# A change to a kernel

A Trainium2 kernel in Tile for eight cores. Each change is traced through the code before it is run; then its result is given, and at the end why.

## The inputs

From the reference program:

~~~python
D_MODEL = 1024
BATCH = 1
SEQ = 512
DEPTH = 2
CHUNK = 64
Q_BLOCK = 128
HEAD_DIM = 64
ROPE_THETA = 10000.0
NORM_EPS = 1e-6
SB_HEADS = 8
SB_WIDTH = SB_HEADS * HEAD_DIM
SW_HEADS = 8
SW_KV_HEADS = 2
SW_WINDOW = 128
SW_WINDOW_CHUNKS = SW_WINDOW // CHUNK
SW_WIDTH = SW_HEADS * HEAD_DIM
SW_KV_WIDTH = SW_KV_HEADS * HEAD_DIM
DF_HEADS = 4
DF_WIDTH = DF_HEADS * 2 * HEAD_DIM
N_BRANCH = 3
IN_SPLIT_WIDTHS = (SB_WIDTH, SB_WIDTH, SB_WIDTH, SB_WIDTH,
                   SW_WIDTH, SW_KV_WIDTH, SW_KV_WIDTH, SW_WIDTH,
                   DF_WIDTH, DF_WIDTH, DF_WIDTH, DF_WIDTH,
                   N_BRANCH * D_MODEL)
IN_WIDTH = sum(IN_SPLIT_WIDTHS)
kernel_name = "hybrid_stickbreak_swa_sink_diffattn_adaln"
_drawn_inputs = setup_float32
def setup_float32(seed: int = 0) -> dict:
    key = jax.random.key(0)
    ks = jax.random.split(key, 20)
    def nrm(k, shape, std):
        return jax.random.normal(k, shape, jnp.float32) * std
    return {
        "x": nrm(ks[0], (BATCH, SEQ, D_MODEL), 1.0),
        "c": nrm(ks[1], (BATCH, D_MODEL), 1.0),
        "norm_gain": 1.0 + nrm(ks[2], (DEPTH, D_MODEL), 0.01),
        "w_ada": nrm(ks[3], (DEPTH, D_MODEL, 3 * D_MODEL), 0.5 * D_MODEL ** -0.5),
        "b_ada": nrm(ks[4], (DEPTH, 3 * D_MODEL), 0.02),
        "w_in": nrm(ks[5], (DEPTH, D_MODEL, IN_WIDTH), D_MODEL ** -0.5),
        "sinks": nrm(ks[6], (DEPTH, SW_HEADS), 0.5),
        "lambda_q1": nrm(ks[7], (DEPTH, HEAD_DIM), 0.1),
        "lambda_k1": nrm(ks[8], (DEPTH, HEAD_DIM), 0.1),
        "lambda_q2": nrm(ks[9], (DEPTH, HEAD_DIM), 0.1),
        "lambda_k2": nrm(ks[10], (DEPTH, HEAD_DIM), 0.1),
        "df_subln_gain": 1.0 + nrm(ks[11], (DEPTH, 2 * HEAD_DIM), 0.01),
        "w_sb_out": nrm(ks[12], (DEPTH, SB_WIDTH, D_MODEL), SB_WIDTH ** -0.5),
        "w_sw_out": nrm(ks[13], (DEPTH, SW_WIDTH, D_MODEL), SW_WIDTH ** -0.5),
        "w_df_out": nrm(ks[14], (DEPTH, DF_WIDTH, D_MODEL), DF_WIDTH ** -0.5),
        "w_out": nrm(ks[15], (DEPTH, D_MODEL, D_MODEL), D_MODEL ** -0.5),
        "final_gain": 1.0 + nrm(ks[16], (D_MODEL,), 0.01),
    }
def setup_float32(seed=0):
    import zlib
    import numpy as np
    out = dict(_drawn_inputs(seed))
    spreads = {}
    factors = {'norm_gain': 8.0,
     'b_ada': 3.63,
     'sinks': 8.0,
     'lambda_q1': 8.0,
     'lambda_k1': 8.0,
     'lambda_q2': 8.0,
     'lambda_k2': 8.0,
     'df_subln_gain': 8.0,
     'final_gain': 5.725}
    for name, (base, spread) in spreads.items():
        noise = np.random.default_rng([zlib.crc32(name.encode()), seed]).standard_normal(out[name].shape)
        drawn = base * np.exp(spread * noise) if base else spread * noise
        out[name] = __import__('jax').numpy.asarray(drawn.astype(out[name].dtype))
    for name, factor in factors.items():
        out[name] = (out[name] * factor).astype(out[name].dtype)
    return out
def setup_inputs():
    return {k: jnp.asarray(v).astype(jnp.bfloat16) for k, v in setup_float32(0).items()}
~~~

## The kernel

This version passes the check below.

~~~python
import math
import numpy as np
import ml_dtypes
from concourse import mybir, bass
AF = mybir.ActivationFunctionType
ALU = mybir.AluOpType
AX = mybir.AxisListType
BF = mybir.dt.bfloat16
F32 = mybir.dt.float32
FH = mybir.dt.float16
NEG = -1.0e30
EPS = 1e-6
SYNC = mybir.DependencyInfo(mybir.DependencyClass.Sync, mybir.DependencyReason.DATA)
def input_shard_spec():
    a = ("core_a", "core_b", "hbm")
    return {"w_ada": (None, None, a), "b_ada": (None, a)}
def _tables():
    d = np.arange(32, dtype=np.float32)
    inv = (1.0 / (np.float32(10000.0) ** (d * 2 / 64))).astype(np.float32)
    ang = np.arange(512, dtype=np.float32)[None, :] * inv[:, None]
    cos = np.tile(np.cos(ang), (4, 1))
    sin = np.tile(np.sin(ang), (4, 1))
    rope = np.concatenate([cos, sin], axis=1)
    ident = np.eye(128, dtype=np.float32)
    prot = np.zeros((128, 128), np.float32)
    for g in range(2):
        for m in range(64):
            if m < 32:
                prot[g * 64 + m + 32, g * 64 + m] = -1.0
            else:
                prot[g * 64 + m - 32, g * 64 + m] = 1.0
    k = np.arange(128)
    ntri = -(k[:, None] > k[None, :]).astype(np.float32)
    nones = -np.ones((128, 128), np.float32)
    sbm = np.where(k[:, None] >= k[None, :], NEG, 0.0).astype(np.float32)
    mq = np.zeros((128, 128), np.float32)
    for g in range(2):
        mq[g * 64 + 0, 0:64] = 1.0
        mq[g * 64 + 1, 64:128] = 1.0
    mk = np.zeros((2, 2, 768), np.float32)
    for par in range(2):
        for c in range(2):
            mk[par, c, 128 * par + 64 * (c + 1):256] = NEG
            mk[par, c, 256 + 128 * (3 - par) + 64 * (c + 1):] = NEG
    mk = mk.reshape(4, 768)
    bf = ml_dtypes.bfloat16
    pair = np.zeros((128, 128), np.float32)
    for i in range(128):
        pair[i, i % 32::32] = 1.0
    consts = np.concatenate([ident, prot, pair, ntri, nones, sbm, mq, -ident], axis=1)
    return rope.astype(np.float32), consts.astype(bf), mk.astype(bf)
def kernel(tc, ins, outs):
    nc = tc.nc
    V, S, G, T, SP = nc.vector, nc.scalar, nc.gpsimd, nc.tensor, nc.sync
    out = outs[0]
    pid = nc.partition_id()
    par = pid % 2
    head = pid // 2
    kvh = pid // 4
    rope_np, consts_np, mk_np = _tables()
    rope_d = nc.inline_tensor(rope_np, name="rope_c")
    consts_d = nc.inline_tensor(consts_np, name="consts_c")
    mk_d = nc.inline_tensor(mk_np, name="mk_c")
    x_in = ins["x"]
    w_in = ins["w_in"]
    import contextlib
    with contextlib.ExitStack() as es:
        P1 = es.enter_context(tc.sbuf_pool(name="p1", bufs=1))
        WK = es.enter_context(tc.sbuf_pool(name="wk", bufs=1))
        PS = es.enter_context(tc.psum_pool(name="ps", bufs=1))
        def t1(name, shape, dt=FH):
            return P1.tile(shape, dt, name=name, tag=name)
        def wk(name, shape, dt=FH, bufs=1, tag=None):
            return WK.tile(shape, dt, name=name, tag=tag or name, bufs=bufs)
        def bank(kind, bufs, dt=F32, cols=512):
            return PS.tile([128, cols], dt, name=kind, tag=kind, bufs=bufs)
        def pj(dt=F32, cols=512):
            return bank("pj", 5, dt, cols)
        def sb():
            return bank("sb", 3)
        def sc(dt=F32, cols=512):
            return bank("pj", 5, dt, cols)
        recent = []
        def load(dst, src, after=None, depth=None):
            d = SP.dma_start(out=dst, in_=src)
            if after is not None:
                tc.add_manual_dep(d.ins, after.ins.name, SYNC, reason="load order")
            if depth is not None and len(recent) >= depth:
                tc.add_manual_dep(d.ins, recent[-depth].ins.name, SYNC, reason="load depth")
            recent.append(d)
            return d
        rows = t1("rows", [128, 128], BF)
        cons = t1("cons", [128, 1024], BF)
        idh = t1("idh", [128, 128])
        ident = cons[:, 0:128]
        proth = cons[:, 128:256]
        ntri = cons[:, 384:512]
        nones = cons[:, 512:640]
        sbm = cons[:, 640:768]
        mq = cons[:, 768:896]
        nident = cons[:, 896:1024]
        wada = [t1(f"wada{l}", [128, 8, 384], BF) for l in range(2)]
        W3 = [t1(f"w3_{l}", [128, 8, 3, 2, 64], BF) for l in range(2)]
        WV = [t1(f"wv_{l}", [128, 8, 256], BF) for l in range(2)]
        WD = [t1(f"wd_{l}", [128, 8, 3, 128], BF) for l in range(2)]
        WM = [t1(f"wm_{l}", [128, 8, 3, 128], BF) for l in range(2)]
        WSS = [t1(f"wss_{l}", [128, 8, 128], BF) for l in range(2)]
        WDF = [t1(f"wdf_{l}", [128, 4, 128], BF) for l in range(2)]
        WO = [P1.tile([128, 8, 1024], BF, name=f"wo_{l}", tag="wo") for l in range(2)]
        xall = WO[0][:, 0:4, :]
        f32c = t1("f32c", [128, 384], F32)
        idf = f32c[:, 0:128]
        prot = f32c[:, 128:256]
        pair = f32c[:, 256:384]
        rope = t1("rope", [128, 2, 512], F32)
        mk = t1("mk", [128, 768], BF)
        lamv = t1("lamv", [128, 4, 2, 64], BF)
        snk = t1("snk", [128, 2, 8], BF)
        dgn = t1("dgn", [128, 2], BF)
        xown_b = t1("xown_b", [128, 2, 256], BF)
        fg = t1("fg", [128, 256], BF)
        modr = [t1(f"modr{l}", [128, 8, 3], F32) for l in range(2)]
        hnr = t1("hnr", [128, 8, 8, 64])
        hnl = t1("hnl", [128, 8, 8, 64])
        yr = t1("yr", [128, 8, 512])
        dr = t1("dr", [128, 8, 256])
        mr = [t1(f"mr{u}", [128, 8, 32]) for u in range(2)]
        hflat = hnr[:].rearrange("p r t c -> p (r t c)")
        hsplit = hflat.rearrange("p (u r f) -> p u r f", u=2, r=8)
        h1 = hflat.rearrange("p (u r t i) -> p u r t i", u=2, r=8, t=8)
        outr = hsplit.bitcast(BF)
        recvs = modr + [hnr, yr, dr] + mr
        cc = es.enter_context(tc.collective(
            replica_groups=[list(range(8))], shared_outs=[t[:] for t in recvs], sems=16))
        sems = iter(cc.sems)
        def bcast(dst, src):
            s = next(sems)
            inc = cc.remote_dma_broadcast_einops(dst, src, remote_sem=s, repeat="R p f -> S p R f")
            cc.wait_inc(s, inc, acquire=[dst])
        def a2a(dst, src):
            s = next(sems)
            inc = cc.remote_dma_broadcast_einops(dst, src, remote_sem=s, rearrange="R p S f -> S p R f")
            cc.wait_inc(s, inc, acquire=[dst])
        def load_ada(l, **kw):
            load(wada[l][:], ins["w_ada"][l].rearrange("(k p) f -> p k f", p=128), **kw)
        def win(l, dst, off, base, n, **kw):
            load(dst, w_in[l].rearrange("(k p) f -> p k f", p=128)[:, :, bass.ds(off + base, n)], **kw)
        def load_qk(l, n=4, **kw):
            win(l, W3[l][:, :, 0, 0, :], pid * 64, 0, 64, **kw)
            win(l, W3[l][:, :, 0, 1, :], pid * 64, 512, 64, **kw)
            win(l, WD[l][:, :, 1, :], head * 128, 3840, 128, **kw)
            if n == 4:
                load_dq(l, **kw)
        def load_dq(l, **kw):
            win(l, WD[l][:, :, 0, :], head * 128, 3328, 128, **kw)
        def load_rest(l, **kw):
            win(l, W3[l][:, :, 1, 0, :], pid * 64, 2048, 64, **kw)
            win(l, W3[l][:, :, 1, 1, :], kvh * 64, 2560, 64, **kw)
            win(l, WV[l][:, :, 0:64], pid * 64, 1024, 64, **kw)
            win(l, WV[l][:, :, 64:128], kvh * 64, 2688, 64, **kw)
            win(l, WV[l][:, :, 128:256], head * 128, 4352, 128, **kw)
            win(l, W3[l][:, :, 2, 0, :], pid * 64, 1536, 64, **kw)
            win(l, W3[l][:, :, 2, 1, :], pid * 64, 2816, 64, **kw)
            win(l, WD[l][:, :, 2, :], head * 128, 4864, 128, **kw)
        def load_wm(l, **kw):
            for b in (2, 0, 1):
                win(l, WM[l][:, :, b, :], pid * 128, 5376 + b * 1024, 128, **kw)
                kw.pop("after", None)
        def load_branch(l, **kw):
            cols = bass.ds(pid * 128, 128)
            load(WDF[l][:], ins["w_df_out"][l].rearrange("(r p) f -> p r f", p=128)[:, :, cols], **kw)
            load(WSS[l][0:64], ins["w_sb_out"][l].rearrange("(r p) f -> p r f", p=64)[:, :, cols], **kw)
            load(WSS[l][64:128], ins["w_sw_out"][l].rearrange("(r p) f -> p r f", p=64)[:, :, cols], **kw)
        def load_wo(l, **kw):
            for k in range(4):
                load(WO[l][:, 2 * k:2 * k + 2],
                     ins["w_out"][l, 256 * k:256 * k + 256].rearrange("(r p) f -> p r f", p=128), **kw)
        G.memset(rows[:], 0.0)
        load(rows[0:8], ins["c"][0].rearrange("(k p) -> k p", p=128))
        load(cons[:, 0:128], consts_d[:, 0:128])
        load(rows[32:38], ins["b_ada"].rearrange("l (j p) -> (l j) p", p=128))
        load(rows[64:80], ins["norm_gain"].rearrange("l (t p) -> (l t) p", p=128))
        xv = x_in[0].rearrange("(b p) f -> p b f", p=128)
        for b in range(4):
            load(xall[:, b], xv[:, b])
        load_ada(0)
        load_qk(0, n=3)
        G.tensor_copy(idh[:], ident)
        mhalf = t1("mhalf", [128, 4], F32)
        G.memset(mhalf[:], -0.5)
        qks = t1("qks", [128, 1], F32)
        G.memset(qks[0:64], 0.125)
        G.memset(qks[64:128], 1.0)
        vsh = t1("vsh", [128, 4, 64])
        G.memset(vsh[0:64, 0, :], 0.0)
        G.memset(mk[:], 0.0)
        wz = t1("wz", [128, 512], BF)
        G.memset(wz[:], 0.0)
        def warm(n, ps=None):
            ps = ps or pj()
            for _ in range(n):
                T.matmul(ps[:], lhsT=wz[:, 0:128], rhs=wz[:], start=True, stop=True)
        ct = t1("ct", [128, 8], F32)
        cs = t1("cs", [128, 8, 2])
        cols = t1("cols", [128, 96], F32)
        pc = pj(BF, 1024)
        T.transpose(pc[:, 0:32], rows[0:32], ident[0:32, 0:32])
        c_sb = cols[:, 0:8]
        V.tensor_copy(c_sb, pc[:, 0:8])
        S.activation(out=ct[:], in_=c_sb, func=AF.Tanh, scale=0.5)
        V.scalar_tensor_tensor(out=ct[:], in0=ct[:], scalar=1.0, in1=c_sb, op0=ALU.add, op1=ALU.mult)
        V.tensor_scalar(ct[:], ct[:], 0.5, None, op0=ALU.mult)
        V.tensor_copy(cs[:, :, 0], ct[:])
        V.tensor_tensor(out=cs[:, :, 1], in0=ct[:], in1=cs[:, :, 0], op=ALU.subtract)
        bada = cols[:, 32:38].rearrange("p (l j) -> p l j", l=2)
        ng = cols[:, 64:80].rearrange("p (l t) -> p l t", l=2)
        scol = [t1(f"scol{l}", [128, 8], F32) for l in range(2)]
        gB = [t1(f"gB{l}", [128, 256], F32) for l in range(2)]
        mts = [modr[l][:].rearrange("p r j -> p (r j)") for l in range(2)]
        def mod_product(l, ps=None):
            ps = ps or pj()
            for j in range(3):
                for k in range(8):
                    T.matmul(ps[:, 2 * j:2 * j + 2], lhsT=wada[l][:, k, 128 * j:128 * j + 128], rhs=cs[:, k, :],
                             start=(k == 0), stop=(k == 7))
            return ps
        def mod_send(l, ps):
            ms = t1(f"ms{l}", [128, 3], F32)
            pv = ps[:, 0:6].rearrange("p (j a) -> p j a", a=2)
            V.tensor_tensor(out=ms[:], in0=pv[:, :, 0], in1=bada[:, l, :], op=ALU.add)
            last = V.tensor_tensor(out=ms[:], in0=pv[:, :, 1], in1=ms[:], op=ALU.add)
            bcast(modr[l][:], ms[:])
            return last
        def scale_cols(l):
            V.scalar_tensor_tensor(out=scol[l][:], in0=mts[l][:, 8:16], scalar=1.0, in1=ng[:, l, :], op0=ALU.add, op1=ALU.mult)
        def gate_rows(l):
            gcb = wk("gcb", [128, 8, 32])
            V.tensor_scalar(gcb[:], mts[l][:, 16:24].unsqueeze(2).to_broadcast([128, 8, 32]), 0.25, None, op0=ALU.mult)
            ps = pj()
            for j in range(2):
                for q in range(4):
                    T.matmul(ps[32 * q:32 * q + 32, 128 * j:128 * j + 128], lhsT=gcb[:, 2 * q + j, :], rhs=ident,
                             start=True, stop=True)
            S.activation(out=gB[l][:], in_=ps[:, 0:256], func=AF.Copy)
        sB = t1("sB", [128, 256], F32)
        shl = t1("shl", [128, 2, 8, 32])
        def scale_rows_prep():
            sv = scol[1][:].unsqueeze(2).to_broadcast([128, 8, 32])
            V.tensor_copy(shl[:, 0], sv)
            V.tensor_tensor(out=shl[:, 1], in0=sv, in1=shl[:, 0], op=ALU.subtract)
        def scale_rows():
            ps = pj()
            for j in range(2):
                for i in range(2):
                    for q in range(4):
                        T.matmul(ps[32 * q:32 * q + 32, 128 * j:128 * j + 128], lhsT=shl[:, i, 2 * q + j, :], rhs=ident,
                                 start=(i == 0), stop=(i == 1))
            S.activation(out=sB[:], in_=ps[:, 0:256], func=AF.Copy)
        ssq4 = t1("ssq4", [128, 5], F32)
        rs4 = t1("rs4", [128, 4], F32)
        dg = t1("dg", [128, 4, 2, 128])
        jk = hnl[:].rearrange("p r t c -> p (r t c)")
        def sq(b, lo, hi, col, on_act):
            junk = jk[:, 1024 * b + lo:1024 * b + hi]
            if on_act:
                S.activation(out=junk, in_=xall[:, b, lo:hi], func=AF.Square, accum_out=ssq4[:, col:col + 1])
            else:
                V.scalar_tensor_tensor(out=junk, in0=xall[:, b, lo:hi], scalar=1.0, in1=xall[:, b, lo:hi], op0=ALU.mult,
                                       op1=ALU.mult, accum_out=ssq4[:, col:col + 1])
        pc = pj(BF, 1024)
        T.transpose(pc[:, 0:128], rows[:], ident)
        V.tensor_copy(cols[:, 32:96], pc[:, 32:96])
        mod_ps0 = pj()
        warm_ps = pj()
        warm(14, warm_ps)
        xT = [bank(k, n) for k, n in (("pj", 5), ("pj", 5), ("pj", 5), ("sb", 3), ("sb", 3), ("sb", 3), ("pj", 5), ("pj", 5))]
        def turn(b, ts):
            for t in ts:
                for i in range(2):
                    T.matmul(xT[t][:, 128 * b:128 * b + 128], lhsT=xall[:, b, 128 * t:128 * t + 128], rhs=dg[:, b, i],
                             start=(i == 0), stop=(i == 1))
        dgf = wk("th", [128, 512], F32, bufs=4)
        for b in range(4):
            if b < 3:
                sq(b, 0, 1024, b, b != 1)
            else:
                sq(b, 0, 512, 3, True)
                sq(b, 512, 1024, 4, False)
                V.tensor_tensor(out=ssq4[:, 3:4], in0=ssq4[:, 3:4], in1=ssq4[:, 4:5], op=ALU.add)
            ms4 = wk("ms4", [128, 1], F32, bufs=2)
            V.tensor_scalar(ms4[:], ssq4[:, b:b + 1], 1.0 / 1024, EPS, op0=ALU.mult, op1=ALU.add)
            G.tensor_tensor(out=rs4[:, b:b + 1], in0=ms4[:], in1=mhalf[:, 0:1], op=ALU.pow)
        for b in range(4):
            db = dgf[:, 128 * b:128 * b + 128]
            V.tensor_scalar(db, ident, rs4[:, b:b + 1], None, op0=ALU.mult)
            V.tensor_copy(dg[:, b, 0], db)
            V.tensor_tensor(out=dg[:, b, 1], in0=db, in1=dg[:, b, 0], op=ALU.subtract)
            turn(b, range(6))
            if b == 0:
                mod_product(0, mod_ps0)
        mod_done = mod_send(0, mod_ps0)
        for b in range(4):
            turn(b, (6, 7))
        load_dq(0, after=mod_done)
        load(rope[:], rope_d[:, :].rearrange("p (a s) -> p a s", a=2), after=mod_done)
        load(cons[:, 128:1024], consts_d[:, 128:1024], after=mod_done)
        for g in range(2):
            load(mk[64 * g:64 * g + 2], mk_d[bass.ds(par * 2, 2), :])
        load_rest(0)
        load_wm(0)
        load(snk[:].rearrange("p l h -> p (l h)"),
             ins["sinks"].rearrange("(o l) h -> o (l h)", o=1).to_broadcast([128, 16]))
        for i, n in enumerate(("lambda_q1", "lambda_k1", "lambda_q2", "lambda_k2")):
            load(lamv[:, i].rearrange("p l d -> p (l d)"), ins[n].rearrange("(o l) d -> o (l d)", o=1).to_broadcast([128, 128]))
        load(dgn[:], ins["df_subln_gain"].rearrange("l p -> p l"))
        load_ada(1)
        load_branch(0, depth=4)
        for q in range(4):
            load(xown_b[32 * q:32 * q + 32],
                 x_in[0, bass.ds(pid * 64, 64), 256 * q:256 * q + 256].rearrange("(u i) c -> i u c", u=2), depth=4)
            load(fg[32 * q:32 * q + 32, :],
                 ins["final_gain"][256 * q:256 * q + 256].rearrange("(o f) -> o f", o=1).to_broadcast([32, 256]), depth=4)
        load_wo(0, depth=4)
        load_qk(1, depth=4)
        load_rest(1, depth=4)
        scale_cols(0)
        for t in range(8):
            hf = wk("th", [128, 512], F32, bufs=4)
            hv = hf[:].rearrange("p (r c) -> p r c", r=8)
            S.activation(out=hf[:], in_=xT[t][:], func=AF.Identity, scale=scol[0][:, t:t + 1], bias=mts[0][:, t:t + 1])
            V.tensor_copy(hnr[:, :, t, :], hv)
            lo = (G if t in (0, 2, 4, 6) else V).tensor_tensor(out=hnl[:, :, t, :], in0=hv, in1=hnr[:, :, t, :], op=ALU.subtract)
            low = lo if t == 6 else (None if t < 6 else low)
        ropesel = t1("ropesel", [128, 2, 2, 128], F32)
        c0 = G.tensor_copy(f32c[:], cons[:, 0:384])
        tc.add_manual_dep(c0.ins, low.ins.name, SYNC, reason="after the activations")
        c0 = G.tensor_copy(ropesel[:, :, 0, :], rope[:, :, bass.ds(par * 128, 128)])
        tc.add_manual_dep(c0.ins, low.ins.name, SYNC, reason="after the activations")
        c0 = G.tensor_copy(ropesel[:, :, 1, :], rope[:, :, bass.ds((3 - par) * 128, 128)])
        tc.add_manual_dep(c0.ins, low.ins.name, SYNC, reason="after the activations")
        lprod = t1("lprod", [128, 2, 2, 64], F32)
        lsum = t1("lsum", [128, 4], F32)
        nlam = t1("nlam", [128, 2], F32)
        gn = t1("gn", [128, 2], F32)
        sk = t1("sk", [128, 2, 1], F32)
        xs = [t1(f"xs{u}", [128, 256], F32) for u in range(2)]
        linit = [0.8 - 0.6 * math.exp(-0.3 * l) for l in range(2)]
        def small_scalars(after):
            p0 = V.tensor_tensor(out=lprod[:, 0], in0=lamv[:, 0], in1=lamv[:, 1], op=ALU.mult)
            tc.add_manual_dep(p0.ins, after.ins.name, SYNC, reason="off the critical path")
            V.tensor_tensor(out=lprod[:, 1], in0=lamv[:, 2], in1=lamv[:, 3], op=ALU.mult)
            V.tensor_reduce(out=lsum[:], in_=lprod[:].rearrange("p a l d -> p (a l) d"), axis=AX.X, op=ALU.add)
            S.activation(out=lsum[:], in_=lsum[:], func=AF.Exp)
            for l in range(2):
                V.scalar_tensor_tensor(out=nlam[:, l:l + 1], in0=lsum[:, 2 + l:3 + l], scalar=-linit[l], in1=lsum[:, l:l + 1],
                                       op0=ALU.add, op1=ALU.subtract)
                V.tensor_scalar(gn[:, l:l + 1], dgn[:, l:l + 1], 1.0 - linit[l], None, op0=ALU.mult)
            V.tensor_copy(sk[:], snk[:, :, bass.ds(pid, 1)])
        def row_rstd(u):
            junk = wk(f"junk{u}", [128, 256])
            ssq = wk(f"ssq{u}", [128, 1], F32)
            S.activation(out=junk[:], in_=xs[u][:], func=AF.Square, accum_out=ssq[:])
            ps = sc()
            T.matmul(ps[:, 0:1], lhsT=pair, rhs=ssq[:], start=True, stop=True)
            m = wk(f"msx{u}", [128, 1], F32)
            V.tensor_scalar(m[:], ps[:, 0:1], 1.0 / 1024, EPS, op0=ALU.mult, op1=ALU.add)
            r = wk(f"rstd{u}", [128, 1], F32)
            G.tensor_tensor(out=r[:], in0=m[:], in1=mhalf[:, 0:1], op=ALU.pow)
            return r
        def layer(l):
            w3, wvv, wd, wm = W3[l], WV[l], WD[l], WM[l]
            QD = F32 if l == 0 else FH
            rot = prot if l == 0 else proth
            blks = (par, 3 - par)
            two = l == 0
            def rows(h, t):
                return h[:, :, t, :] if two else h1[:, :, :, t, :].rearrange("p u r i -> p r u i")
            def split(ps):
                return ps.rearrange("p (r u i) -> p u r i", u=2, i=32)
            def proj(ps, lhs, sel=False, part=None):
                last = 7 if part is None else 15
                for i, h in (((0, hnr),) if part in (None, 0) else ((1, hnl),)):
                    for t in range(8):
                        k = 8 * i + t
                        if not sel:
                            T.matmul(ps[:, 0:512], lhsT=lhs(t), rhs=rows(h, t), start=(k == 0), stop=(k == last))
                        else:
                            for X, blk in enumerate(blks):
                                rs = bass.ds(blk * 2, 2)
                                T.matmul(ps[:, 128 * X:128 * X + 128], lhsT=lhs(t),
                                         rhs=(h[:, rs, t, :] if two else h1[:, :, rs, t, :].rearrange("p u r i -> p r u i")),
                                         start=(k == 0 and X == 0), stop=(k == last), skip_group_check=True)
            def rotary(ps, n, cosv, sinv, scale, outs_, alloc):
                xf = wk(f"ropex{l}", [128, 512], QD, bufs=2)
                S.activation(out=xf[:, 0:n], in_=ps[:, 0:n], func=AF.Identity, scale=scale)
                rp = alloc()
                T.matmul(rp[:, 0:n], lhsT=rot, rhs=xf[:, 0:n], start=True, stop=True)
                ta = wk("ropea", [128, 512], QD if l == 0 else FH, tag=f"ropea{l}")
                tb = wk("ropeb", [128, 512], QD if l == 0 else FH, tag=f"ropeb{l}", bufs=2)
                G.tensor_tensor(out=tb[:, 0:n], in0=xf[:, 0:n], in1=cosv, op=ALU.mult)
                V.tensor_tensor(out=ta[:, 0:n], in0=rp[:, 0:n], in1=sinv, op=ALU.mult)
                for dst, lo, hi in outs_:
                    last = V.tensor_tensor(out=dst, in0=ta[lo:hi, 0:n], in1=tb[lo:hi, 0:n], op=ALU.add)
                return last
            fsb = lambda t: w3[:, t, 0].rearrange("p a c -> p (a c)")
            fsw = lambda t: w3[:, t, 1].rearrange("p a c -> p (a c)")
            fdk = lambda t: wd[:, t, 1, :]
            fdq = lambda t: wd[:, t, 0, :]
            psb_, psk, psq, psw_ = pj(), pj(), pj(), pj()
            if two:
                for t in range(8):
                    T.matmul(psb_[:], lhsT=fsb(t), rhs=hnr[:, :, t, :], start=(t == 0), stop=(t == 7))
                    T.matmul(psk[:], lhsT=fdk(t), rhs=hnr[:, :, t, :], start=(t == 0), stop=False)
                proj(psk, fdk, part=1)
                proj(psq, fdq, sel=True, part=0)
                proj(psq, fdq, sel=True, part=1)
                proj(psw_, fsw, part=0)
            else:
                for u in range(2):
                    for ps, f in ((psb_, fsb), (psk, fdk), (psw_, fsw)):
                        for t in range(8):
                            T.matmul(split(ps[:])[:, u], lhsT=f(t), rhs=h1[:, u, :, t, :], start=(t == 0), stop=(t == 7))
                proj(psq, fdq, sel=True)
            qq = wk("qq", [64, 512])
            kk = wk("kk", [64, 512])
            S.activation(out=qq[:], in_=psb_[0:64], func=AF.Copy, scale=0.125)
            kcopy = V.tensor_copy(kk[:], psb_[64:128])
            zb = [sb() for _ in range(3)]
            zreg = [zb[0][:, 0:512], zb[1][:, 0:384], zb[2][:, 0:256], zb[1][:, 384:512]]
            for a in (0, 1, 3, 2):
                T.matmul(zreg[a], lhsT=kk[0:64, 128 * a:128 * a + 128], rhs=qq[0:64, 128 * a:512], start=True, stop=False)
                T.matmul(zreg[a][:, 0:128], lhsT=ident, rhs=sbm, start=False, stop=True)
            if l == 1:
                load_wm(1, depth=4, after=kcopy)
                load_branch(1, depth=4)
                load_wo(1, depth=4)
            dk = wk(f"dk{l}", [128, 512], QD)
            dq = wk(f"dq{l}", [128, 256], QD)
            rotary(psk, 512, rope[:, 0], rope[:, 1], 1.0, ((dk[:], 0, 128),), sc)
            dq_done = rotary(psq, 256, ropesel[:, 0].rearrange("p a s -> p (a s)"), ropesel[:, 1].rearrange("p a s -> p (a s)"),
                   0.125, ((dq[:], 0, 128),), sc)
            spt = [wk(f"spt{i}", [128, 512], BF) for i in range(3)]
            lst = [wk(f"lst{i}", [128, 512], BF) for i in range(3)]
            for i, n in enumerate((512, 512, 256)):
                S.activation(out=spt[i][:, 0:n], in_=zb[i][:, 0:n], func=AF.Softplus)
                S.activation(out=lst[i][:, 0:n], in_=zb[i][:, 0:n], func=AF.Softplus, scale=-1.0)
            spreg = [spt[0][:, 0:512], spt[1][:, 0:384], spt[2][:, 0:256], spt[1][:, 384:512]]
            qw = wk(f"qw{l}", [64, 512], QD)
            kw = wk(f"kw{l}", [64, 512], QD)
            if two:
                proj(psw_, fsw, part=1)
            vv = wk("vv", [128, 4, 256])
            def values(i):
                ps = pj()
                for b in range(2):
                    blk = 2 * i + b
                    for t in range(8):
                        for h in range(2 if two else 4):
                            n = 64 if two else 32
                            T.matmul(ps[n * h:n * h + n, 256 * b:256 * b + 256],
                                     lhsT=(hnr[:, 2 * blk + h, t, :] if two else h1[:, h % 2, 2 * blk + h // 2, t, :]),
                                     rhs=wvv[:, t, :], start=(t == 0), stop=(t == 7))
                S.activation(out=vv[:, 2 * i:2 * i + 2].rearrange("p b c -> p (b c)"), in_=ps[:], func=AF.Copy)
            values(0)
            dmx = wk("dmx", [128, 2, 2], F32)
            dsum = wk("dsum", [128, 2, 2], F32)
            dp = wk("dp", [128, 2, 768])
            def df_scores(X, alloc):
                n = 256 * (X + 1)
                pss = [alloc(), alloc()]
                for c in range(2):
                    lo = 64 * c
                    T.matmul(pss[c][:, 0:n], lhsT=dq[lo:lo + 64, 128 * X:128 * X + 128], rhs=dk[lo:lo + 64, 0:n],
                             start=True, stop=False)
                for c in range(2):
                    lo = 64 * c
                    T.matmul(pss[c][:, 0:n], lhsT=mq[lo:lo + 64], rhs=mk[lo:lo + 64, 256 * X:256 * X + n],
                             start=False, stop=True)
                for c in range(2):
                    V.tensor_reduce(out=dmx[:, X, c:c + 1], in_=pss[c][:, 0:n], axis=AX.X, op=ALU.max, negate=True)
                    S.activation(out=dp[:, c, 256 * X:256 * X + n], in_=pss[c][:, 0:n], func=AF.Exp,
                                 bias=dmx[:, X, c:c + 1], accum_out=dsum[:, X, c:c + 1])
            df_scores(1, sc)
            if l == 0:
                mod_send(1, mod_product(1))
            else:
                values(1)
            rotary(psw_, 512, rope[:, 0], rope[:, 1], qks[:], ((qw[:], 0, 64), (kw[:], 64, 128)), pj)
            df_scores(0, pj)
            if l == 0:
                small_scalars(dq_done)
            drt = wk("drt", [128, 2], F32)
            V.reciprocal(drt[:], dsum[:, :, 1])
            V.scalar_tensor_tensor(out=drt[:], in0=drt[:], scalar=nlam[:, l:l + 1], in1=dsum[:, :, 0], op0=ALU.mult, op1=ALU.mult)
            deps = wk("deps", [128, 2], F32)
            V.scalar_tensor_tensor(out=deps[:], in0=dsum[:, :, 0], scalar=EPS, in1=dsum[:, :, 0], op0=ALU.mult, op1=ALU.mult)
            if l == 0:
                values(1)
            V.tensor_copy(vsh[0:64, 1:4, :], vv[64:128, 0:3, 64:128])
            V.tensor_copy(vsh[64:128, 0:4, :], vv[0:64, 0:4, 64:128])
            Gz = wk("Gz", [128, 512])
            ps = pj()
            proj(ps, lambda t: w3[:, t, 2].rearrange("p a c -> p (a c)"))
            th = wk("th", [128, 512], F32, bufs=4)
            S.activation(out=th[:], in_=ps[:], func=AF.Tanh, scale=0.5)
            V.scalar_tensor_tensor(out=Gz[:], in0=th[:], scalar=1.0, in1=ps[:], op0=ALU.add, op1=ALU.mult)
            ws = pj()
            V.memset(ws[0:64, 0:64], NEG)
            for c in range(8):
                lo = 64 * (c % 2)
                o = 128 * (c // 2)
                if c == 0:
                    T.matmul(ws[0:64, 64:128], lhsT=qw[:, 0:64], rhs=kw[:, 0:64], start=True, stop=True)
                else:
                    T.matmul(ws[lo:lo + 64, o:o + 128], lhsT=qw[:, 64 * c:64 * c + 64],
                             rhs=kw[:, 64 * c - 64:64 * c + 64], start=True, stop=True)
            nmx = wk("nmx", [128, 4], F32)
            V.tensor_reduce(out=nmx[:], in_=ws[:].rearrange("p (a b) -> p a b", a=4), axis=AX.X, op=ALU.max)
            V.tensor_scalar(nmx[:], nmx[:], sk[:, l, :], -1.0, op0=ALU.max, op1=ALU.mult)
            wp = wk("wp", [128, 4, 128])
            wsum = wk("wsum", [128, 4], F32)
            wsk = wk("wsk", [128, 4], F32)
            S.activation(out=wsk[:], in_=nmx[:], func=AF.Exp, bias=sk[:, l, :])
            for b in range(4):
                S.activation(out=wp[:, b], in_=ws[:, 128 * b:128 * b + 128], func=AF.Exp, bias=nmx[:, b:b + 1],
                             accum_out=wsum[:, b:b + 1])
            wr = wk("wr", [128, 4], F32)
            V.tensor_tensor(out=wsum[:], in0=wsum[:], in1=wsk[:], op=ALU.add)
            V.reciprocal(wr[:], wsum[:])
            for b in range(4):
                V.tensor_scalar(wp[:, b], wp[:, b], wr[:, b:b + 1], None, op0=ALU.mult)
            Gd = wk("Gd", [128, 256])
            ps = pj()
            proj(ps, lambda t: wd[:, t, 2, :], sel=True)
            th = wk("th", [128, 512], F32, bufs=4)
            S.activation(out=th[:, 0:256], in_=ps[:, 0:256], func=AF.Tanh, scale=0.5)
            V.tensor_scalar(th[:, 0:256], th[:, 0:256], 1.0, gn[:, l:l + 1], op0=ALU.add, op1=ALU.mult)
            V.tensor_tensor(out=Gd[:], in0=th[:, 0:256], in1=ps[:, 0:256], op=ALU.mult)
            dpT = wk("dpT", [128, 2, 768])
            for c in range(2):
                dT = sc(FH, 1024)
                for k in (2, 3, 4, 5, 0, 1):
                    T.transpose(dT[:, 128 * k:128 * k + 128], dp[:, c, 128 * k:128 * k + 128], idh[:])
                if c == 0:
                    V.tensor_copy(dpT[:, c], dT[:, 0:768])
                else:
                    S.activation(out=dpT[:, c], in_=dT[:, 0:768], func=AF.Copy)
            for i, n in enumerate((512, 512, 256)):
                T.matmul(zb[i][:, 0:n], lhsT=nident, rhs=lst[i][:, 0:n], start=True, stop=False, skip_group_check=True)
            def later_keys(a):
                for b in range(a, 4):
                    o = 128 * (b - a)
                    n = 512 - 128 * b
                    T.matmul(zreg[a][:, o:o + n], lhsT=(ntri if a == b else nones), rhs=spreg[b][:, 0:n],
                             start=False, stop=(b == 3), skip_group_check=True)
            later_keys(0)
            po = sc()
            pov = po[:].rearrange("p (x c e) -> p x c e", x=2, c=2)
            for c in range(2):
                for X in range(2):
                    for k in range(2 * X + 2):
                        T.matmul(pov[:, X, c], lhsT=dpT[:, c, 256 * X + 128 * k:256 * X + 128 * k + 128],
                                 rhs=vv[:, k, 128:256], start=(k == 0), stop=(k == 2 * X + 1))
            for a in range(1, 4):
                later_keys(a)
            od0 = wk("od0", [128, 2, 128], F32)
            od = wk("od", [128, 2, 128], F32)
            S.activation(out=od0[:], in_=pov[:, :, 0], func=AF.Copy)
            dms = wk("dms", [128, 2], F32)
            for X in range(2):
                V.scalar_tensor_tensor(out=od[:, X], in0=pov[:, X, 1], scalar=drt[:, X:X + 1], in1=od0[:, X],
                                       op0=ALU.mult, op1=ALU.add)
                junk = wk("junkd", [128, 128])
                V.scalar_tensor_tensor(out=junk[:], in0=od[:, X], scalar=1.0, in1=od[:, X], op0=ALU.mult, op1=ALU.mult,
                                       accum_out=dms[:, X:X + 1])
            V.scalar_tensor_tensor(out=dms[:], in0=dms[:], scalar=1.0 / 128, in1=deps[:], op0=ALU.mult, op1=ALU.add)
            drs = wk("drs", [128, 2], F32)
            G.tensor_tensor(out=drs[:], in0=dms[:], in1=mhalf[:, 0:2], op=ALU.pow)
            dn = wk("dn", [128, 256])
            for X in range(2):
                V.tensor_scalar(dn[:, 128 * X:128 * X + 128], od[:, X], drs[:, X:X + 1], None, op0=ALU.mult)
            wT = [wk(f"wT{i}", [128, 512], tag=f"lst{i}") for i in range(3)]
            for i, n in enumerate((512, 512, 256)):
                S.activation(out=wT[i][:, 0:n], in_=zb[i][:, 0:n], func=AF.Exp)
            wreg = [wT[0][:, 0:512], wT[1][:, 0:384], wT[2][:, 0:256], wT[1][:, 384:512]]
            wpT = wk("wpT", [128, 512])
            pT = pj(FH, 512)
            for b in range(4):
                T.transpose(pT[:, 128 * b:128 * b + 128], wp[:, b], idh[:])
            V.tensor_copy(wpT[:], pT[:])
            gt = [wk(f"gt{b}", [128, 512]) for b in range(3)]
            gps = pj()
            def first_gate(ts):
                for t in ts:
                    T.matmul(gps[:], lhsT=wm[:, t, 2, :], rhs=rows(hnr, t), start=(t == 0), stop=(t == 7))
            first_gate(range(0, 3))
            ysnd = wk("ysnd", [128, 512])
            py2 = sb()
            for c in range(8):
                b = c // 2
                vw = vv[:, b, 64:128] if c % 2 else vsh[:, b, :]
                T.matmul(py2[64:128, 64 * c:64 * c + 64], lhsT=vw, rhs=wpT[:, 64 * c:64 * c + 64], start=True, stop=True)
            V.tensor_tensor(out=ysnd[64:128], in0=py2[64:128], in1=Gz[64:128], op=ALU.mult)
            bcast(yr[64:128], ysnd[64:128])
            py = sb()
            for a in range(4):
                T.matmul(py[0:64, 128 * a:512], lhsT=vv[:, a, 0:64], rhs=wreg[a], start=(a == 0), stop=(a == 3))
            V.tensor_tensor(out=ysnd[0:64], in0=py[0:64], in1=Gz[0:64], op=ALU.mult)
            bcast(yr[0:64], ysnd[0:64])
            first_gate(range(3, 6))
            pt = sc(FH, 512)
            for X in range(2):
                T.transpose(pt[:, 128 * X:128 * X + 128], dn[:, 128 * X:128 * X + 128], idh[:])
            dsnd = wk("dsnd", [128, 256])
            V.tensor_tensor(out=dsnd[:], in0=pt[:, 0:256], in1=Gd[:], op=ALU.mult)
            bcast(dr[:], dsnd[:])
            if l == 0:
                gate_rows(0)
                for u in range(2):
                    V.tensor_copy(xs[u][:], xown_b[:, u])
            first_gate(range(6, 8))
            S.activation(out=gt[2][:], in_=gps[:], func=AF.Tanh, scale=0.5)
            for b in (0, 1):
                ps = pj()
                proj(ps, lambda t: wm[:, t, b, :])
                S.activation(out=gt[b][:], in_=ps[:], func=AF.Tanh, scale=0.5)
            if l == 0:
                scale_cols(1)
                scale_rows_prep()
            mb = [wk(f"mb{b}", [128, 512]) for b in range(3)]
            dv = dr[:].rearrange("p h (r u i) -> p h u r i", u=2, i=32)
            yv = yr[:].rearrange("p h (r u i) -> p h u r i", u=2, i=32)
            def merged(u):
                cs_ = slice(256 * u, 256 * u + 256)
                psb, psw, pdf = (sb(), sb(), sb()) if u == 0 else (pj(), pj(), pj())
                ri = lambda a: a.rearrange("p (r i) -> p r i", i=32)
                def gated(b, ps):
                    V.scalar_tensor_tensor(out=ri(mb[b][:, cs_]), in0=split(gt[b][:])[:, u], scalar=1.0, in1=ri(ps[:, 0:256]),
                                           op0=ALU.add, op1=ALU.mult)
                for h in range(4):
                    for i, (a, o, n, f) in enumerate(((0, 0, 2, 0), (1, 2, 4, 0), (0, 6, 2, 2))):
                        T.matmul(pdf[:, 32 * o:32 * (o + n)], lhsT=WDF[l][:, h, :],
                                 rhs=dv[:, 2 * h + a, u, f:f + n, :], start=(h == 0 and i == 0), stop=(h == 3),
                                 skip_group_check=True)
                gated(2, pdf)
                for r in range(8):
                    T.matmul(psb[:, 0:256], lhsT=WSS[l][0:64, r, :], rhs=yv[0:64, r, u], start=(r == 0), stop=(r == 7))
                gated(0, psb)
                V.tensor_tensor(out=mb[2][:, cs_], in0=mb[2][:, cs_], in1=mb[0][:, cs_], op=ALU.add)
                for r in range(8):
                    T.matmul(psw[:, 0:256], lhsT=WSS[l][64:128, r, :], rhs=yv[64:128, r, u], start=(r == 0), stop=(r == 7))
                gated(1, psw)
                msnd = wk(f"msnd{u}", [128, 8, 32])
                done = V.tensor_tensor(out=msnd[:].rearrange("p s c -> p (s c)"), in0=mb[2][:, cs_], in1=mb[1][:, cs_],
                                       op=ALU.add)
                a2a(mr[u][:], msnd[:])
                return done
            merged(0)
            mdone = merged(1)
            if l == 0:
                scale_rows()
                gate_rows(1)
        def project_out(l, u):
            po = pj()
            for r in range(8):
                for q in range(4):
                    T.matmul(po[32 * q:32 * q + 32, 0:256], lhsT=mr[u][:, r, :], rhs=WO[l][:, r, 256 * q:256 * q + 256],
                             start=(r == 0), stop=(r == 7))
            xg = wk("xg", [128, 256], F32, bufs=2)
            V.tensor_tensor(out=xg[:], in0=po[:, 0:256], in1=gB[l][:], op=ALU.mult)
            V.tensor_tensor(out=xs[u][:], in0=xs[u][:], in1=xg[:], op=ALU.add)
        pe_order = es.enter_context(tc.manual_schedule(engines={mybir.EngineType.PE}))
        shb = mts[1][:, 0:8].unsqueeze(2).to_broadcast([128, 8, 32])
        def next_norm(u, r):
            xn = wk(f"xn{u}", [128, 256], F32)
            V.scalar_tensor_tensor(out=xn[:], in0=xs[u][:], scalar=r[:], in1=sB[:], op0=ALU.mult, op1=ALU.mult)
            pt = sc()
            for j in range(2):
                T.transpose(pt[:, 128 * j:128 * j + 128], xn[:, 128 * j:128 * j + 128], idf)
            hT = t1(f"hT{u}", [128, 8, 32])
            V.tensor_tensor(out=hT[:].rearrange("p (q j) i -> p j q i", j=2),
                            in0=pt[:, 0:256].rearrange("p (j q i) -> p j q i", j=2, q=4),
                            in1=shb.rearrange("p (q j) i -> p j q i", j=2), op=ALU.add)
            bcast(hsplit[:, u], hT[:].rearrange("p t i -> p (t i)"))
        layer(0)
        warm(3)
        project_out(0, 0)
        project_out(0, 1)
        r0 = row_rstd(0)
        warm(4)
        r1 = row_rstd(1)
        next_norm(0, r0)
        warm(3)
        next_norm(1, r1)
        warm(4)
        layer(1)
        def final(u, r):
            of = t1(f"of{u}", [128, 256], BF)
            V.scalar_tensor_tensor(out=of[:], in0=xs[u][:], scalar=r[:], in1=fg[:], op0=ALU.mult, op1=ALU.mult)
            bcast(outr[:, u], of[:])
            dst = out[0].rearrange("(r u i) f -> u i r f", u=2, i=32)
            for q in range(4):
                (SP, S if u else SP)[q % 2].dma_start(out=dst[u, :, :, 256 * q:256 * q + 256], in_=outr[32 * q:32 * q + 32, u])
        warm(4)
        project_out(1, 0)
        project_out(1, 1)
        r0 = row_rstd(0)
        r1 = row_rstd(1)
        final(0, r0)
        final(1, r1)
~~~

## The check

Each version is built for the chip and then run in the instruction-level simulator with its race detector on. The run must end, and the outputs must be finite and agree with the reference within bounds. A version can fail by a data race, a semaphore race, a deadlock, NaN or inf, wrong values, a read of memory that it has not written, or a refusal by the build. The simulator fills memory that was never written with NaN and refuses most reads of bytes that still belong to an earlier tile. Tile gives a tile its slot at its first write; tiles of one tag take their slots in the order in which the code first writes them, while other ready work may be reordered; a deadlock over slots is found when the kernel is built.

## Change 1, to the kernel above

~~~diff
--- before.py
+++ after.py
@@ -19,14 +19,14 @@
     inv = (1.0 / (np.float32(10000.0) ** (d * 2 / 64))).astype(np.float32)
     ang = np.arange(512, dtype=np.float32)[None, :] * inv[:, None]
     cos = np.tile(np.cos(ang), (4, 1))
-    sin = np.tile(np.sin(ang), (4, 1))
+    sin = np.concatenate([-np.sin(ang), np.sin(ang)] * 2, axis=0)
     rope = np.concatenate([cos, sin], axis=1)
     ident = np.eye(128, dtype=np.float32)
     prot = np.zeros((128, 128), np.float32)
     for g in range(2):
         for m in range(64):
             if m < 32:
-                prot[g * 64 + m + 32, g * 64 + m] = -1.0
+                prot[g * 64 + m + 32, g * 64 + m] = 1.0
             else:
                 prot[g * 64 + m - 32, g * 64 + m] = 1.0
     k = np.arange(128)
@@ -131,7 +131,7 @@
         outr = hsplit.bitcast(BF)
         recvs = modr + [hnr, yr, dr] + mr
         cc = es.enter_context(tc.collective(
-            replica_groups=[list(range(8))], shared_outs=[t[:] for t in recvs], sems=16))
+            replica_groups=[list(range(8))], shared_outs=[t[:] for t in recvs], sems=18))
         sems = iter(cc.sems)
         def bcast(dst, src):
             s = next(sems)
@@ -307,22 +307,22 @@
         for g in range(2):
             load(mk[64 * g:64 * g + 2], mk_d[bass.ds(par * 2, 2), :])
         load_rest(0)
-        load_wm(0)
+        load_wm(0, depth=3)
         load(snk[:].rearrange("p l h -> p (l h)"),
              ins["sinks"].rearrange("(o l) h -> o (l h)", o=1).to_broadcast([128, 16]))
         for i, n in enumerate(("lambda_q1", "lambda_k1", "lambda_q2", "lambda_k2")):
             load(lamv[:, i].rearrange("p l d -> p (l d)"), ins[n].rearrange("(o l) d -> o (l d)", o=1).to_broadcast([128, 128]))
         load(dgn[:], ins["df_subln_gain"].rearrange("l p -> p l"))
-        load_ada(1)
-        load_branch(0, depth=4)
+        load_ada(1, depth=3)
+        load_branch(0, depth=2)
         for q in range(4):
             load(xown_b[32 * q:32 * q + 32],
-                 x_in[0, bass.ds(pid * 64, 64), 256 * q:256 * q + 256].rearrange("(u i) c -> i u c", u=2), depth=4)
+                 x_in[0, bass.ds(pid * 64, 64), 256 * q:256 * q + 256].rearrange("(u i) c -> i u c", u=2), depth=2)
             load(fg[32 * q:32 * q + 32, :],
-                 ins["final_gain"][256 * q:256 * q + 256].rearrange("(o f) -> o f", o=1).to_broadcast([32, 256]), depth=4)
-        load_wo(0, depth=4)
-        load_qk(1, depth=4)
-        load_rest(1, depth=4)
+                 ins["final_gain"][256 * q:256 * q + 256].rearrange("(o f) -> o f", o=1).to_broadcast([32, 256]), depth=2)
+        load_wo(0, depth=2)
+        load_qk(1, depth=2)
+        load_rest(1, depth=2)
         scale_cols(0)
         for t in range(8):
             hf = wk("th", [128, 512], F32, bufs=4)
@@ -370,7 +370,6 @@
         def layer(l):
             w3, wvv, wd, wm = W3[l], WV[l], WD[l], WM[l]
             QD = F32 if l == 0 else FH
-            rot = prot if l == 0 else proth
             blks = (par, 3 - par)
             two = l == 0
             def rows(h, t):
@@ -393,8 +392,13 @@
             def rotary(ps, n, cosv, sinv, scale, outs_, alloc):
                 xf = wk(f"ropex{l}", [128, 512], QD, bufs=2)
                 S.activation(out=xf[:, 0:n], in_=ps[:, 0:n], func=AF.Identity, scale=scale)
-                rp = alloc()
-                T.matmul(rp[:, 0:n], lhsT=rot, rhs=xf[:, 0:n], start=True, stop=True)
+                if l == 0:
+                    rp = wk("ropexr", [128, 512], F32, bufs=2)
+                    for g in range(4):
+                        S.dma_start(out=rp[32 * g:32 * g + 32, 0:n], in_=xf[32 * (g ^ 1):32 * (g ^ 1) + 32, 0:n])
+                else:
+                    rp = alloc()
+                    T.matmul(rp[:, 0:n], lhsT=proth, rhs=xf[:, 0:n], start=True, stop=True)
                 ta = wk("ropea", [128, 512], QD if l == 0 else FH, tag=f"ropea{l}")
                 tb = wk("ropeb", [128, 512], QD if l == 0 else FH, tag=f"ropeb{l}", bufs=2)
                 G.tensor_tensor(out=tb[:, 0:n], in0=xf[:, 0:n], in1=cosv, op=ALU.mult)
@@ -417,8 +421,8 @@
                 proj(psw_, fsw, part=0)
             else:
                 for u in range(2):
-                    for ps, f in ((psb_, fsb), (psk, fdk), (psw_, fsw)):
-                        for t in range(8):
+                    for ps, f, t in [(ps, f, 4 * k + t) for k in range(2) for ps, f in ((psb_, fsb), (psk, fdk), (psw_, fsw))
+                                     for t in range(4)]:
                             T.matmul(split(ps[:])[:, u], lhsT=f(t), rhs=h1[:, u, :, t, :], start=(t == 0), stop=(t == 7))
                 proj(psq, fdq, sel=True)
             qq = wk("qq", [64, 512])
@@ -431,9 +435,9 @@
                 T.matmul(zreg[a], lhsT=kk[0:64, 128 * a:128 * a + 128], rhs=qq[0:64, 128 * a:512], start=True, stop=False)
                 T.matmul(zreg[a][:, 0:128], lhsT=ident, rhs=sbm, start=False, stop=True)
             if l == 1:
-                load_wm(1, depth=4, after=kcopy)
-                load_branch(1, depth=4)
-                load_wo(1, depth=4)
+                load_wm(1, depth=2, after=kcopy)
+                load_branch(1, depth=2)
+                load_wo(1, depth=2)
             dk = wk(f"dk{l}", [128, 512], QD)
             dq = wk(f"dq{l}", [128, 256], QD)
             rotary(psk, 512, rope[:, 0], rope[:, 1], 1.0, ((dk[:], 0, 128),), sc)
@@ -681,7 +685,9 @@
             V.tensor_tensor(out=hT[:].rearrange("p (q j) i -> p j q i", j=2),
                             in0=pt[:, 0:256].rearrange("p (j q i) -> p j q i", j=2, q=4),
                             in1=shb.rearrange("p (q j) i -> p j q i", j=2), op=ALU.add)
-            bcast(hsplit[:, u], hT[:].rearrange("p t i -> p (t i)"))
+            hf = hT[:].rearrange("p t i -> p (t i)")
+            for k in range(2):
+                bcast(hsplit[:, u, :, 128 * k:128 * k + 128], hf[:, 128 * k:128 * k + 128])
         layer(0)
         warm(3)
         project_out(0, 0)
~~~

### Trace

1. The hunks, in order.
 - `_tables`: the `sin` rows become -sin, +sin per 32-row group, and `prot` loses its -1.
 - `sems=16` becomes 18.
 - The loads get `depth=3` or `depth=2`; only SP order is touched.
 - `rot` is dropped.
 - `rotary`, layer 0: the matmul into a `pj` bank becomes four `S.dma_start` into a new tag `ropexr` (F32 [128,512], bufs=2).
 - Layer 1 projections: the t loop is cut into halves around the three banks.
 - `load_wm(1)`, `load_branch(1)` and `load_wo(1)` get `depth=2`.
 - `next_norm`: one broadcast of 256 columns becomes two of 128.

2. Does the sign still come out right? The sin table is `np.concatenate([-np.sin(ang), np.sin(ang)] * 2, axis=0)`: 4 × 32 = 128 rows, 512 columns, as before. Layer 1 computes out[m] = sum over k of prot[k,m]·x[k]. For m=0 this is now +x[32], times -sin; before it was -x[32] times +sin. For m=40 it is x[8] times +sin, unchanged. `ropesel` copies from the same `rope`, so dq carries the same signs. Layer 0: g=0 reads rows 32*(0^1)=32..63, g=1 reads 0..31, g=2 reads 96..127, g=3 reads 64..95. Row 0 gets x[32] with -sin and row 32 gets x[0] with +sin. Equal to the old product.

3. Who else used `rot` or `prot`? The layer 1 line names `proth`, which is `cons[:, 128:256]`, loaded from the changed constants. `f32c` is still copied whole, and `idf` and `pair` stay valid. No read lost its writer.

4. Are the four DMAs legal and ordered? Both sides are SBUF, F32 to F32, with partitions in dim 0; the ACT queue is HWDGE and there is no cast. The row count is 32, so sixteen SDMA engines share it. xf is written by `S.activation` before; the DMA must wait for its completion, not only its issue, and Tile generates that wait from the overlap of xf. `V.tensor_tensor(out=ta..., in0=rp...)` reads rows 0..127, columns 0..n; the DMAs write 4 × 32 rows and the same n. For psq, n=256 on both sides. No unwritten byte is read. In the multiply both SBUF inputs start at partition 0 (`rp` and `rope[:, 1]` or `ropesel`), so the quadrant hazard of VectorE does not arise.

5. Can the slots of `ropexr` block? There are three calls: psk takes slot 0, psq slot 1, psw_ slot 0 again. The third write waits for the first call's `ta` multiply, which waits for its own DMAs, whose source xf was written long before. The third xf reuses `ropex0` slot 0 and waits for the first DMAs and for the G multiply. None depends on the third call. No cycle. A `pj` slot less is taken per layer 0 call, so the 5-bank ring has less pressure: psb_, psk, psq, psw_, then `values(0)`, then the scores after psb_ and psk have been read by ACT and V.

6. Accumulation groups of layer 1. For u=0, k=0: psb_ t=0..3, psk t=0..3, psw_ t=0..3; k=1: each bank t=4..7. Start is at t=0 and stop at t=7. The comprehension gives `4 * k + t`, so t runs 0..7 once per bank. Does a start of u=1 clear the bits of an open u=0 group in the same 2 KiB bank? The u loop is outermost, so every u=0 group has stopped first, and PE follows code order through `manual_schedule`. The three banks are distinct tiles. First-write order is psb_, psk, psw_, psq, as before.

7. Semaphores of the collective. Uses of `next(sems)`: mod_send(0) 1, mod_send(1) 1, layer 0 yr twice, dr, mr twice = 5, next_norm 2 × 2 = 4, layer 1 = 5, final 2. Sum 18, which equals `sems=18`. Each broadcast has its own semaphore, so no two transfers share a count.

8. The split broadcast. `hsplit` is p,u,r,f with f=256; the slice `128 * k:128 * k + 128` is [128,8,128], and hf gives [128,128], matching "R p f -> S p R f". f = 32t+i, so k=0 carries t=0..3 and k=1 carries t=4..7, as the matmul halves want. Each acquires its own dst, and a matmul with t=5 overlaps the second dst. Could a peer write hnr while this core still reads it in layer 0? A peer's next_norm needs its mr from all cores. This core's `msnd` needs gt[0..2], whose projections are the last reads of hnr, and PE completes matmuls in program order. Closed for both halves.

9. Load depths. `depth=2` waits on `recent[-2]`, an earlier load. Does any earlier load wait on a later one? `load_wm(1, depth=2, after=kcopy)` waits on kcopy, which needs only W3[1], loaded in `load_rest(1)`. `load_wo(1)` waits for the slot of WO[0], released after `project_out(0, 1)`, which precedes layer 1 on PE. `load_wo(0)` waits for the reads of xall by `turn`. No cycle.

10. Space. The new tag adds 2 × 2048 = 4096 bytes. Pool p1: the weights and WO run to 82432 after wo; f32c, rope, mk, lamv, snk, dgn, xown_b, fg, modr make 92416; hnr, hnl, yr, dr, mr 122112; the tiles from mhalf to cols 124160; scol through dg 130496; ropesel through `of` 137792. Pool wk: gcb, th, ms4 and the row_rstd tiles 9984; rope tiles with ropexr 29440; qq to dq 36096; spt, lst 42240; qw, kw 48384; vv through dpT 59392; od through dsnd 67904; mb, msnd, xg, xn 76096. Together 213888, and 209792 before.

11. The Trainium skill's SBUF page gives 224 KiB active (229376) and about 208 KiB (212992) after a 16 KiB descriptor scratch for software-generated DMA. The sum is 896 above the second figure and 15488 below the first. It assumes that every tag holds separate bytes throughout and that the scratch is exactly 16 KiB. The printed DMAs are issued from SP and S, none directly from G; the internals of `remote_dma_broadcast_einops` and the allocator's exact limit are left out. So a refusal is possible but not established.

12. Weighing. Signs, orders, groups, counts and slots close. The riskiest new access is the layer 0 DMA swap into `rp`; it closes on `S.dma_start(out=rp[32 * g:32 * g + 32, 0:n], ...)` covering all 128 rows before the multiply. The one open fault is space, a build refusal, if the limit is the approximate 208 KiB taken strictly. The forecast is a pass, with that refusal as the main alternative.

Verdict before the run: it passes the check (chance of passing: 64 in 100).

### Result

The version was refused by the build.

~~~text
ValueError: Not enough space for pool "wk" with 74.3125 kb per partition, max_allocated=0 in MemoryType.SB. There was 73.28125 kb per partition left
Pool allocated at kernel.py:80
~~~

## Trying a fix

Steps 10 and 11 found it: `wk` wants 74.3125 KiB, the 76096 bytes of step 10, and 73.28125 KiB (75040) are left, 1056 too few. `ropexr` added 4096. A repair must free 1056; one `ropexr` slot frees 2048 and keeps the swap.

~~~diff
--- before.py
+++ after.py
@@ -394,5 +394,5 @@
                 S.activation(out=xf[:, 0:n], in_=ps[:, 0:n], func=AF.Identity, scale=scale)
                 if l == 0:
-                    rp = wk("ropexr", [128, 512], F32, bufs=2)
+                    rp = wk("ropexr", [128, 512], F32, bufs=1)
                     for g in range(4):
                         S.dma_start(out=rp[32 * g:32 * g + 32, 0:n], in_=xf[32 * (g ^ 1):32 * (g ^ 1) + 32, 0:n])
~~~

`wk` falls to 74048 bytes, 992 below the 75040 left. The swaps of psq and psw_ now each wait for the `ta` multiply of the call before, which precedes them in the code and needs nothing of the later call, so no cycle over slots arises. The refusal hid everything after allocation: a race in the four DMAs or in the split broadcast could still show, but the trace closes both, so a pass is likely. Chance of passing: 87 in 100.

The patched version passed the check.

The patched version passed, so `wk` fits at 74048 bytes with one `ropexr` slot, and the check found no race, deadlock or wrong value in the DMA swap or the split broadcast; it was not run on a chip. The patch cures the fault for the check. It gives up the overlap of one call's swap with the previous call's `ta` multiply. The unread `prot` columns of `f32c` are another place to save, though their 512 bytes alone would be too few.

## Why change 1 failed

All SBUF pools open at the same time share one SBUF budget per partition, and here a tag costs its size times its `bufs`, whether or not its slots are in use together. The SBUF page of the Trainium skill gives 224 KiB less a 16 KiB descriptor scratch, about 208 KiB. Pool `p1` with what was left for `wk` makes 212832, which is 160 below that; the 160 likely sit in allocations that are not printed. Before the change `wk` needed 72000 bytes and fitted; against the same 75040 that leaves 3040 to spare, and `ropexr` asked for 4096.

On a chip. The build refuses this version, so no program exists and nothing reaches a chip.

The trace in hindsight. Step 10 is right to the byte for `wk`: its 76096 is the message's figure, and its 137792 for `p1` agrees with the room left, within 160 bytes of the 208 KiB.

Step 11 computed the decisive excess of 896 over 212992 and then left it open, noting that "The printed DMAs are issued from SP and S, none directly from G". The SBUF page of the Trainium skill subtracts the 16 KiB without such a condition. With every printed tag counted, an excess over the usable figure called for a forecast of refusal; the real shortfall was 160 more. Step 12 then ranked that excess below a pass.

The sum could also have prompted a look at what change 1 left behind: step 3 noted that `f32c` "is still copied whole", but not that `prot` had lost its last reader. Step 5 found no need for two `ropexr` slots to avoid a cycle, and the patched version passed with one.

Step 9 leaves out a load: `kcopy` reads `psb_`, whose weights `W3[1][:, :, 0]` come from `load_qk(1)`, not `load_rest(1)`, and it needs the received `hnr` besides. Its finding of no cycle stands, since `load_qk(1)` also comes before `load_wm(1)`.

To carry over. When a change adds an SBUF tag to a nearly full kernel, add up all SBUF pools that are open at the same time, in bytes, and hold the sum against about 208 KiB per partition on trn2, with the 16 KiB scratch taken off even if the kernel prints no DMA issued from GpSimd. A sum over that figure is a forecast of refusal.
